# Transformer block with latent attention, Fourier mixing, convolution and routed experts

A Trainium2 kernel in Tile, and a series of changes to it. Each change is traced through the code, then its result is given.

The kernel normalises 1024 tokens and projects them with `mm3`, which sums three products of high and low F32R parts. It then forms latent attention, Fourier and convolution outputs, and the normalised rows of the output projection are stored in `h1_d`. A router assigns the rows to 32 experts, whose loop gathers rows into `gx`, runs `gate_up`, `hidden` and `down`, and scatters into `y_d`; a dynamic loop takes overflow blocks, and a last loop adds and normalises. Large SBUF tiles share the tags `W`, `H`, `L`, `O` and `M` with fixed slot counts, and PSUM has three `acc` and two `sm` tiles. The framework derives all semaphores from tracked reads and writes, while `manual_schedule` keeps TensorE in code order in the attention part and in the expert loop.

## The inputs

The reference program's inputs, by name, type and shape:

~~~text
x: float32 [1, 1024, 1024]
ln_in_g: float32 [1024]
ln_in_b: float32 [1024]
w_in: float32 [1, 1024, 1696]
g_q: float32 [1, 384]
g_kv: float32 [1, 256]
w_uq: float32 [1, 384, 8, 96]
w_ukv: float32 [1, 256, 8, 128]
w_conv: float32 [1, 3, 256]
w_out: float32 [1, 1024, 1024]
ln1_g: float32 [1, 1024]
ln1_b: float32 [1, 1024]
w_group: float32 [1, 1024, 4]
b_group: float32 [1, 4]
w_router: float32 [1, 1024, 4, 8]
b_router: float32 [1, 4, 8]
w_gate: float32 [1, 4, 8, 1024, 256]
w_up: float32 [1, 4, 8, 1024, 256]
w_down: float32 [1, 4, 8, 256, 1024]
ln2_g: float32 [1, 1024]
ln2_b: float32 [1, 1024]
~~~

## The kernel

This version passes the check below. Parts that the changes do not touch are left out, as marked.

~~~python
import numpy as np
from concourse import bass, mybir
F32 = mybir.dt.float32
F32R = mybir.dt.float32r
BF16 = mybir.dt.bfloat16
I32 = mybir.dt.int32
U32 = mybir.dt.uint32
AF = mybir.ActivationFunctionType
ALU = mybir.AluOpType
AX = mybir.AxisListType
PSUM = bass.MemoryType.PSUM
DRAM = bass.MemoryType.DRAM
P = 128
NTOK = 1024
D = 1024
NT = NTOK // P
KD = D // P
H = 8
QR = 384
KVR = 256
NE = 32
BLK = P
NOV = 15
EMPTY = 4096.0
ALPHA = 2.0 ** 0.25
SCALE = 96 ** -0.5
LN_EPS = 1e-5
RMS_EPS = 1e-6
RF = 4
NF = NTOK // RF
LEAD = 4
HOLD = 0
GA = 6
def constants():
    c = {}
    c["ident"] = np.eye(P, dtype=np.float32)
    inv = (1.0 / (np.float32(10000.0) ** (np.arange(0, 32, 2, dtype=np.float32) / np.float32(32)))).astype(np.float32)
    ang = (np.arange(NTOK, dtype=np.float32)[:, None] * inv[None, :]).astype(np.float32).astype(np.float64)
    cos, sin = np.cos(ang).T, np.sin(ang).T
    c["ropec"] = np.ascontiguousarray(np.tile(np.concatenate([cos, cos], 0), (4, 1)).astype(np.float32))
    c["ropes"] = np.ascontiguousarray(np.tile(np.concatenate([-sin, sin], 0), (4, 1)).astype(np.float32))
    b = np.arange(NF).reshape(2, P)
    k2 = np.arange(NF)
    ft = np.zeros((RF, P, 2, 2, NF))
    for k1 in range(RF):
        for be in range(2):
            m = (b[be][:, None] * (k1 + RF * k2)[None, :]) % NTOK
            ph = 2 * np.pi * m / NTOK
            ft[k1, :, be, 0] = np.cos(ph)
            ft[k1, :, be, 1] = -np.sin(ph)
    c["ft"] = ft.astype(np.float32).reshape(RF, P, 4 * NF)
    i = np.arange(64)
    th = 2 * np.pi * ((i[:, None] * i[None, :]) % 64) / 64
    bd = np.zeros((P, 2, P))
    for g in range(2):
        s = slice(64 * g, 64 * g + 64)
        bd[s, 0, s] = np.cos(th) / 256
        bd[s, 1, s] = np.sin(th) / 256
    c["bd"] = bd.astype(np.float32).reshape(P, 2 * P)
    c["negi"] = -np.eye(NT, dtype=np.float32)
    io = np.zeros((P, 214), np.float32)
    io[:, 0:128] = np.arange(P)[None]
    t = P * np.arange(NT)[None] - EMPTY + np.zeros((P, 1))
    io[:, 128:160] = np.concatenate([t, t, t, t + NTOK], 1)
    io[:, 160:192] = np.arange(P)[:, None]
    io[:, 192:199] = 128 * np.arange(1, 8)[None]
    io[:, 199:214] = np.arange(1, 1 + NOV)[None]
    c["io"] = io
    c["tri"] = (np.arange(P)[:, None] < np.arange(P)[None]).astype(np.float32)
    return c
def layout(i):
# ... lines 72 to 76 left out
    for j in range(2):
        for s in (1, 2, 0):
            lo = bc + 256 * s + 128 * j
            order.append(w[:, lo:lo + 128])
    z["wt"] = np.stack([t.reshape(KD, P, P).transpose(1, 0, 2).reshape(P, KD * P) for t in order])
    wpe = np.concatenate([w[:, 640:672], w[:, 656:672], w[:, 640:656]], 1)
    z["wpe"] = wpe.reshape(KD, P, 64).transpose(1, 0, 2).reshape(P, KD * 64)
    def col(v):
        return v.reshape(-1, P).T
# ... lines 86 to 90 left out
    def wqt(cols):
        return cols.reshape(3, P, P).transpose(1, 0, 2).reshape(P, 3 * P)
# ... lines 93 to 109 left out
def build(tc, nc, A, dbg=None, stop=None):
    import contextlib
    V, S, G, T = nc.vector, nc.scalar, nc.gpsimd, nc.tensor
    ctx = contextlib.ExitStack()
    cp = ctx.enter_context(tc.tile_pool(name="cp", bufs=1))
    tp = ctx.enter_context(tc.tile_pool(name="tp", bufs=1))
    sp = ctx.enter_context(tc.tile_pool(name="sp", bufs=2))
    dp = ctx.enter_context(tc.tile_pool(name="dp", bufs=1, space=DRAM))
    pp = ctx.enter_context(tc.tile_pool(name="pp", bufs=1, space=PSUM))
    SLOTS = {"W": 7, "H": 16, "L": 10, "O": 8, "M": 6}
    def dump(name, ap):
        if dbg and name in dbg:
            nc.sync.dma_start(A[name], ap)
    def f32(ap):
        return ap.bitcast(F32)
    def big(tag, name, dt=F32, shape=(P, 1024)):
        return tp.tile(list(shape), dt, name=name, tag=tag, bufs=SLOTS[tag])
    def acc(name="acc"):
        return pp.tile([P, 1024], F32, name=name, tag="acc", bufs=3)
    def sm(name="sm"):
        return pp.tile([P, 512], F32, name=name, tag="sm", bufs=2)
    def s2(name, shape=(P, 512)):
        return sp.tile(list(shape), F32, name=name, tag="s2", bufs=4)
    def qtile(name, dt=F32):
        return sp.tile([P, 512], dt, name=name, bufs=1)
    def split(src, hi, lo):
        S.activation(hi, src, AF.Copy)
        V.tensor_sub(lo, src, f32(hi))
    def mm3(out, lh, ll, rh, rl, start, stop):
        T.matmul(out, lh, rh, start=start, stop=False)
        T.matmul(out, lh, rl, start=False, stop=False)
        T.matmul(out, ll, rh, start=False, stop=stop)
    def view(v, **ns):
        ks = " ".join(ns)
        return v.rearrange(f"p ({ks}) -> p {ks}", **dict(list(ns.items())[1:]))
    def half(i):
        return slice(512 * i, 512 * i + 512)
    def tok(t):
        return slice(t * P, (t + 1) * P)
    ident = cp.tile([P, P], F32, name="ident")
    nc.scalar.dma_start(ident, A["ident"])
    vec = cp.tile([P, 43], F32, name="vec")
# ... lines 152 to 155 left out
    eps = cp.tile([P, 2], F32, name="eps")
    V.memset(eps[:, 0:1], LN_EPS)
    V.memset(eps[:, 1:2], RMS_EPS)
    ones = cp.tile([P, P], F32, name="ones")
    V.memset(ones, 1.0)
    bd = big("L", "bd", F32, (P, 2 * P))
    negi = cp.tile([NT, NT], F32, name="negi")
    ah_d = dp.tile([NTOK, D], F32, name="ah_d")
    pa_d = dp.tile([NTOK, D], F32, name="pa_d")
    h1_d = dp.tile([NTOK, D], F32, name="h1_d")
    y_d = dp.tile([2 * NTOK, D], F32, name="y_d")
    def stats(src):
        st = sp.tile([P, 2, 6], F32, name="st", bufs=4)
        for j in range(2):
            V.bn_stats(st[:, j], src[:, half(j)])
        mv = sp.tile([P, 2], F32, name="mv", bufs=4)
        V.bn_aggr(mv, st)
        rs = sp.tile([P, 1], F32, name="rs", bufs=4)
        S.activation(rs, mv[:, 1:2], AF.Sqrt, bias=eps[:, 0:1])
        V.reciprocal(rs, rs)
        return mv[:, 0:1], rs
    hh = [big("H", f"hh{k}", F32R) for k in range(KD)]
    hl = [big("H", f"hl{k}", F32R) for k in range(KD)]
    xt = [big("O", "xt") for t in range(NT)]
    wts = {}
    def load_w(j):
        n = 512 if j == "pe" else 1024
        raw = big("W", "wr", F32, (P, n))
        nc.sync.dma_start(raw, A["wpe"] if j == "pe" else A["wt"][j])
        wts[j] = [raw, n]
    def split_w(j):
        raw, n = wts[j]
        wh, wl = big("W", "wh", F32R, (P, n)), big("W", "wl", F32R, (P, n))
        split(raw, wh, wl)
        wts[j] = (wh, wl)
    for t in range(4):
        nc.sync.dma_start(xt[t], A["x"][tok(t)])
    for t in range(4, 6):
        nc.sync.dma_start(xt[t], A["x"][tok(t)])
    load_w(5)
    for t in range(6, 8):
        nc.sync.dma_start(xt[t], A["x"][tok(t)])
    load_w(6)
    ag, ab = big("M", "ag"), big("M", "ab")
    nc.sync.dma_start(ag, A["rows"][0:1].to_broadcast([P, D]))
    nc.sync.dma_start(ab, A["rows"][1:2].to_broadcast([P, D]))
    nc.scalar.dma_start(bd, A["bd"])
    nc.scalar.dma_start(negi, A["negi"])
    def ln_tile(t):
        mu, rs = stats(xt[t])
        if t % 2 == 0:
            V.tensor_scalar(xt[t], xt[t], mu, rs, op0=ALU.subtract, op1=ALU.mult)
        else:
            nb = sp.tile([P, 1], F32, name="nb")
            V.tensor_scalar(nb, mu, rs, -1.0, op0=ALU.mult, op1=ALU.mult)
            S.activation(xt[t], xt[t], AF.Identity, bias=nb, scale=rs)
    def scaled_residual(t):
        al = big("M", "al")
        G.tensor_tensor(al, xt[t], ag, ALU.mult)
        G.tensor_tensor(al, al, ab, ALU.add)
        nc.sync.dma_start(ah_d[tok(t)], al)
    def transp(hf_, k):
        ps = sm("tr")
        for j in range(4):
            T.transpose(ps[:, tok(j)], xt[4 * hf_ + j][:, tok(k)], ident)
        h = s2("hf")
        S.activation(h, ps, AF.Identity, bias=lnb[:, k:k + 1], scale=lng[:, k:k + 1])
        V.tensor_copy(hh[k][:, half(hf_)], h)
        V.tensor_sub(hl[k][:, half(hf_)], h, f32(hh[k][:, half(hf_)]))
    IP = {}
    def inproj_half(j, i):
        wh, wl = wts[j]
        m = 64 if j == "pe" else P
        if j not in IP:
            IP[j] = acc("ip")
        for k in range(KD):
            mm3(IP[j][:m, half(i)], wh[:, k * m:(k + 1) * m], wl[:, k * m:(k + 1) * m], hh[k][:, half(i)],
                hl[k][:, half(i)], k == 0, k == KD - 1)
    def inproj(j):
        for i in range(2):
            inproj_half(j, i)
        return IP[j]
    with tc.high_priority():
        for t in range(4):
            ln_tile(t)
    for k in range(KD):
        transp(0, k)
        if k == 1:
            split_w(5)
    for t in range(4, 8):
        ln_tile(t)
    inproj_half(5, 0)
    split_w(6)
    load_w(0)
    inproj_half(6, 0)
    for k in range(KD):
        transp(1, k)
    S.activation(ag, ag, AF.Copy, scale=ALPHA)
    S.activation(ab, ab, AF.Copy, scale=ALPHA)
    for t in range(NT):
        scaled_residual(t)
    inproj_half(5, 1)
    split_w(0)
    inproj_half(6, 1)
    load_w(1)
    oT = [None] * 4
    oh4, ol4 = {}, {}
    fu = []
    def fourier_in(ct, ps):
        fT = big("L", "fT")
        S.activation(fT, ps, AF.Copy)
        av = [big("L", "fa", F32, (P, 4, 256)) for _ in range(2)]
        for t in range(8):
            ps = sm("fc")
            T.matmul(ps[:, :256], fT[:, tok(t)], bd, start=True, stop=True)
            S.activation(av[t // 4][:, t % 4], ps[:, :256], AF.Copy)
        return av
    def butterfly(av):
        x02, x13 = (av[0][:, 0:2], av[1][:, 0:2]), (av[0][:, 2:4], av[1][:, 2:4])
# ... lines 275 to 278 left out
        G.tensor_tensor(pp_, x13[0], x13[1], ALU.add)
        G.tensor_tensor(m_, x02[0], x02[1], ALU.subtract)
        G.tensor_tensor(mm_, x13[0], x13[1], ALU.subtract)
        u = [big("M", "fu", F32, (P, 2, 2, 256)) for _ in range(2)]
        us = [u[0][:, 0], u[0][:, 1], u[1][:, 0], u[1][:, 1]]
        G.tensor_tensor(us[0], p_, pp_, ALU.add)
        G.tensor_tensor(us[2], p_, pp_, ALU.subtract)
        G.tensor_tensor(us[1][:, :, 0:128], m_[:, :, 0:128], mm_[:, :, 128:256], ALU.subtract)
        G.tensor_tensor(us[1][:, :, 128:256], m_[:, :, 128:256], mm_[:, :, 0:128], ALU.add)
        G.tensor_tensor(us[3][:, :, 0:128], m_[:, :, 0:128], mm_[:, :, 128:256], ALU.add)
        G.tensor_tensor(us[3][:, :, 128:256], m_[:, :, 128:256], mm_[:, :, 0:128], ALU.subtract)
        fu.append(us)
    ft = {}
    def load_ft(k1):
        ft[k1] = big("W", "ftab", F32, (P, 2, 2, NF))
        nc.sync.dma_start(ft[k1].rearrange("p a b n -> p (a b n)"), A["ft"][k1])
    def fourier_out(k1, ct):
        m = 2 + ct
        if k1 == 0:
            oh4[m], ol4[m] = big("O", "oFh", F32R), big("O", "oFl", F32R)
        hi, lo = (o.rearrange("p (k r) -> p r k", r=RF)[:, k1] for o in (oh4[m], ol4[m]))
        ps = sm("fy")
        n = 0
        for be in range(2):
            for ri in range(2):
                T.matmul(ps[:, :NF], fu[ct][k1][:, be, 128 * ri:128 * ri + 128], ft[k1][:, be, ri], start=n == 0,
                         stop=n == 3)
                n += 1
        S.activation(hi, ps[:, :NF], AF.Copy)
        V.tensor_sub(lo, ps[:, :NF], f32(hi))
    fa0 = fourier_in(0, IP[5])
    inproj_half(0, 0)
    fa1 = fourier_in(1, IP[6])
    inproj_half(0, 1)
    split_w(1)
    load_w(2)
    class Latent:
        def __init__(self, n):
            self.n, self.cf, self.sq = n, [], None
        def add(self, ps):
            c = big("O", "cf")
            V.tensor_copy(c, ps)
            s = big("O", "sq")
            S.activation(s, ps, AF.Square)
            if self.sq is not None:
                G.tensor_tensor(s, s, self.sq, ALU.add)
            self.sq = s
            self.cf.append(c)
        def norm(self):
            self.rst = big("O", "rst")
            for i in range(2):
                ps = sm("ms")
                T.matmul(ps, ones, self.sq[:, half(i)], start=True, stop=True)
                S.activation(self.rst[:, half(i)], ps, AF.Sqrt, bias=eps[:, 1:2], scale=1.0 / self.n)
                V.reciprocal(self.rst[:, half(i)], self.rst[:, half(i)])
        def done(self):
            out = []
            for c in self.cf:
                V.tensor_mul(c, c, self.rst)
                ch, cl = big("L", "ch", F32R), big("L", "cl", F32R)
                split(c, ch, cl)
                out.append((ch, cl))
            return out
    lkv, lq = Latent(KVR), Latent(QR)
    lkv.add(IP[0])
    inproj(1)
    lkv.add(IP[1])
    butterfly(fa0)
    split_w(2)
    load_w(3)
    inproj(2)
    lq.add(IP[2])
    lkv.norm()
    split_w(3)
    load_w(4)
    butterfly(fa1)
    inproj(3)
    lq.add(IP[3])
    ckv = lkv.done()
    split_w(4)
    load_w("pe")
    inproj(4)
    lq.add(IP[4])
    split_w("pe")
    load_w(7)
    ropek = [big("O", "ropek", F32, (32, 1024)) for _ in range(2)]
    nc.sync.dma_start(ropek[0], A["ropec"][0:32])
    nc.sync.dma_start(ropek[1], A["ropes"][0:32])
    inproj("pe")
    lq.norm()
    kr, k2 = big("O", "kr", F32, (32, 1024)), big("O", "k2", F32, (32, 1024))
    V.tensor_mul(kr, IP["pe"][0:32], ropek[0])
    V.tensor_mul(k2, IP["pe"][32:64], ropek[1])
    V.tensor_add(kr, kr, k2)
    S.activation(kr, kr, AF.Copy, scale=SCALE)
    krs = big("O", "krs")
    krh, krl = krs[0:32], krs[32:64]
    S.activation(krh.bitcast(F32R), kr, AF.Copy)
    V.tensor_sub(krl, kr, krh)
    split_w(7)
    load_w(8)
    cvs, cvy = {}, {}
    inproj(7)
    cvs[0] = big("O", "cs")
    S.activation(cvs[0], IP[7], AF.Copy)
    cq = lq.done()
    split_w(8)
    load_w(9)
    def conv_mid(j, ps):
        up = big("O", "up")
        V.tensor_mul(up, ps, cvs[j])
        y = big("O", "oC")
        V.tensor_scalar(y, up, wconv[:, 3 * j + 1:3 * j + 2], None, op0=ALU.mult)
        V.scalar_tensor_tensor(y[:, 1:], up[:, :NTOK - 1], wconv[:, 3 * j:3 * j + 1], y[:, 1:], op0=ALU.mult, op1=ALU.add)
        V.scalar_tensor_tensor(y[:, :NTOK - 1], up[:, 1:], wconv[:, 3 * j + 2:3 * j + 3], y[:, :NTOK - 1],
                               op0=ALU.mult, op1=ALU.add)
        cvy[j] = y
    def conv_out(j, ps):
        V.tensor_mul(cvy[j], ps, cvy[j])
        oh4[j], ol4[j] = big("O", "oCh", F32R), big("O", "oCl", F32R)
        split(cvy[j], oh4[j], ol4[j])
    inproj(8)
    conv_mid(0, IP[8])
    split_w(9)
    load_w(10)
    inproj(9)
    conv_out(0, IP[9])
    split_w(10)
    load_w(11)
    inproj(10)
    cvs[1] = big("O", "cs")
    S.activation(cvs[1], IP[10], AF.Copy)
    split_w(11)
    load_w(12)
    inproj(11)
    conv_mid(1, IP[11])
    split_w(12)
    def load_kv(name, tag):
        raw = big("W", name + "r")
        nc.sync.dma_start(raw, A[name])
        rv = raw.rearrange("p (a k c) -> p a k c", k=2, c=P if name == "wk" else 512)
        for k in range(2):
            G.tensor_scalar(rv[:, :, k], rv[:, :, k], gkv[:, k:k + 1], 0.0, op0=ALU.mult, op1=ALU.add)
        h_, l_ = big(tag, name + "h", F32R), big(tag, name + "l", F32R)
        split(raw, h_, l_)
        return h_, l_
    wvh, wvl = load_kv("wv", "W")
    wkh, wkl = load_kv("wk", "M")
    inproj(12)
    conv_out(1, IP[12])
    for n, (ch, cl) in enumerate(ckv + cq):
        dump(f"cn{n}", f32(ch))
    dump("kr", krh)
    dE = {n: big("H", n, F32R) for n in ("QE", "QEl", "KE", "KEl")}
    sets = []
    def new_set():
        d = {n: big("H", f"{n}{len(sets)}", F32R) for n in ("QO", "QOl", "KO", "KOl")}
        d.update(dE)
        sets.append(d)
    new_set()
    vv = [big("H", "v", F32, (P, 2, 512)) for _ in range(4)]
    def const_rows(d, e, zero, one, pe, kh, kl):
        for n in ("K" + e, "K" + e + "l", "Q" + e + "l"):
            G.memset(f32(d[n][zero]), 0.0)
        G.memset(f32(d["K" + e][one]), 1.0)
        V.tensor_copy(d["K" + e][pe], kh)
        V.tensor_copy(d["K" + e + "l"][pe], kl)
    def qw(j):
        raw = qtile("wqr")[:, :3 * P]
        nc.sync.dma_start(raw, A["wq"][j])
        for k in range(3):
            G.tensor_scalar(raw[:, tok(k)], raw[:, tok(k)], gq[:, k:k + 1], 0.0, op0=ALU.mult, op1=ALU.add)
        wh, wl = qtile("wqh", F32R)[:, :3 * P], qtile("wql", F32R)[:, :3 * P]
        split(raw, wh, wl)
        return wh, wl
    def qproj(w):
        ps = acc("qp")
        for i in range(2):
            for k in range(3):
                mm3(ps[:, half(i)], w[0][:, tok(k)], w[1][:, tok(k)], cq[k][0][:, half(i)], cq[k][1][:, half(i)],
                    k == 0, k == 2)
        return ps
    def qnope(hp, ps):
        d = sets[hp % 2]
        S.activation(d["QE"][0:64], ps[0:64], AF.Copy)
        V.tensor_sub(d["QEl"][0:64], ps[0:64], f32(d["QE"][0:64]))
        S.activation(d["QO"][64:128], ps[64:128], AF.Copy)
        V.tensor_sub(d["QOl"][64:128], ps[64:128], f32(d["QO"][64:128]))
    pes = []
    swap = [(i + 16) % 32 for i in range(32)]
    ropes = {}
    def qpe(ps):
        r1, r2 = big("W", "r1"), big("W", "r2")
        V.tensor_mul(r1, ps, ropes["c"])
        V.stream_shuffle(r2, ps, swap)
        V.tensor_mul(r2, r2, ropes["s"])
        G.tensor_tensor(r1, r1, r2, ALU.add)
        rh, rl = big("M", "rh", F32R), big("M", "rl", F32R)
        split(r1, rh, rl)
        pes.append((rh, rl))
    def place_pe(hp):
        d = sets[hp % 2]
        rh, rl = pes[hp // 2]
        b = 64 * (hp % 2)
        S.activation(d["QE"][64:96], f32(rh[b:b + 32]), AF.Copy)
        V.tensor_copy(d["QEl"][64:96], f32(rl[b:b + 32]))
        if hp == 0:
            G.tensor_copy(d["QO"][0:32], rh[b + 32:b + 64])
        else:
            S.activation(d["QO"][0:32], f32(rh[b + 32:b + 64]), AF.Copy)
        V.tensor_copy(d["QOl"][0:32], f32(rl[b + 32:b + 64]))
    def kproj(hp):
        ps = acc("kp")
        for i in range(2):
            for k in range(2):
                ks = slice(hp * 256 + k * P, hp * 256 + (k + 1) * P)
                mm3(ps[:, half(i)], wkh[:, ks], wkl[:, ks], ckv[k][0][:, half(i)], ckv[k][1][:, half(i)], k == 0, k == 1)
        return ps
    def knope(hp, ps):
        d = sets[hp % 2]
        for n, r in (("KE", slice(0, 64)), ("KO", slice(64, 128))):
            S.activation(d[n][r], ps[r], AF.Copy, scale=SCALE)
            V.scalar_tensor_tensor(d[n + "l"][r], ps[r], SCALE, f32(d[n][r]), op0=ALU.mult, op1=ALU.subtract)
    def rows(h):
        if h % 2 == 0:
            return slice(0, 104), slice(96, 128), slice(96, 104)
        return slice(0, 128), slice(32, 64), slice(32, 40)
    def operands(h):
        d = sets[(h // 2) % 2]
        e = "E" if h % 2 == 0 else "O"
        return d["Q" + e], d["Q" + e + "l"], d["K" + e], d["K" + e + "l"]
    mxs = {}
    def max_tile(h, t):
        q, _, k, _ = operands(h)
        r, z, m = rows(h)
        if t == 0:
            G.memset(f32(q[z]), 0.0)
            mxs[h] = sp.tile([P, NT], F32, name="mx")
        ps = acc("mp")
        for i in range(2):
            T.matmul(ps[:, half(i)], q[r, tok(t)], k[r, half(i)], start=True, stop=True)
        V.tensor_reduce(mxs[h][:, t:t + 1], ps, AX.X, ALU.max)
    def max_rows(h):
        q = operands(h)[0]
        m = rows(h)[2]
        ps = sm("mt")
        T.transpose(ps[0:NT, 0:P], mxs[h], ident)
        V.tensor_tensor(q[m].rearrange("r (t j) -> r t j", t=NT),
                        negi[:, :, None].to_broadcast([NT, NT, P]),
                        ps[0:NT, None, 0:P].to_broadcast([NT, NT, P]), ALU.mult)
    def vproj(t):
        ps = acc("vp")[:, 0:512] if t == 7 else sm("vp")
        for k in range(2):
            mm3(ps, ckv[k][0][:, tok(t)], ckv[k][1][:, tok(t)], wvh[:, half(k)], wvl[:, half(k)], k == 0, k == 1)
        S.activation(vv[t // 2][:, t % 2], ps, AF.Copy)
    pvs, prob, ssums = {}, {}, {}
    def score(h, t):
# ... lines 536 to 538 left out
        for i in range(2):
            mm3(ps[:, half(i)], k[r, tok(t)], kl[r, tok(t)], q[r, half(i)], ql[r, half(i)], True, True)
        p = big("W", "p")
        S.activation(p, ps, AF.Exp)
        prob[h, t] = p
        if t == 1:
# ... lines 545 to 548 left out
    def pv(h, t):
        if t == 0:
            pvs[h] = sm("pv")
        p = prob.pop((h, t))
        for i in range(2):
            T.matmul(pvs[h][64 * i:64 * i + 64], vv[t // 2][:, t % 2, 64 * h:64 * h + 64], p[:, half(i)],
                     start=t == 0, stop=t == NT - 1)
    def finish(h):
# ... lines 557 to 559 left out
        num, rec = s2("num"), s2("rec")
        S.activation(num, pvs[h], AF.Copy)
        S.activation(rec, dn, AF.Copy)
        for i in range(2):
            V.reciprocal(rec[:, 256 * i:256 * i + 256], rec[:, 256 * i:256 * i + 256])
        if h % 2 == 0:
            oT[h // 2] = big("O", "oM")
        o = oT[h // 2][64 * (h % 2):64 * (h % 2) + 64]
        for i in range(2):
            hs = slice(64 * i, 64 * i + 64)
# ... lines 570 to 575 left out
    order.enter_context(tc.manual_schedule(engines={mybir.EngineType.PE}))
    qpe(qproj(w1))
    w0 = qw(0)
    const_rows(sets[0], "E", slice(96, 128), slice(96, 104), slice(64, 96), krh, krl)
    knope(0, kproj(0))
    for t in range(2):
        vproj(t)
    qnope(0, qproj(w0))
    const_rows(sets[0], "O", slice(32, 64), slice(32, 40), slice(0, 32), krh, krl)
    w2 = qw(5)
    load_ft(0)
    load_ft(1)
    for t in range(2, 4):
        vproj(t)
    qpe(qproj(w2))
    for t in range(4, 6):
        vproj(t)
    for k1 in range(RF):
        if k1 >= 2:
            load_ft(k1)
        for ct in range(2):
            fourier_out(k1, ct)
    for t in range(6, 8):
        vproj(t)
    place_pe(0)
    quads = {}
    def chunk(d, c, g):
        return d.rearrange("(t p) n -> p t n", p=P)[:, 4 * g:4 * g + 4, 256 * c:256 * c + 256]
    def load_quad(c, g):
        quads[c, g] = big("W", "aq", F32, (P, 4, 256))
        nc.sync.dma_start(quads[c, g], chunk(ah_d, c, g))
    def load_woa(c):
        raw = big("W", "woar")
        nc.sync.dma_start(raw, A["woa"][c])
        wh, wl = big("H", "woah", F32R), big("H", "woal", F32R)
        split(raw, wh, wl)
        return view(wh, m=4, n=256), view(wl, m=4, n=256)
    def early_pair(w, c, q):
        ps = sm("ep")
        for j in range(2):
            for m in range(4):
                ts = tok(2 * q + j)
                mm3(ps[:, 256 * j:256 * j + 256], oh4[m][:, ts], ol4[m][:, ts], w[0][:, m], w[1][:, m], m == 0, m == 3)
        x = quads[c, q // 2][:, 2 * (q % 2):2 * (q % 2) + 2]
        V.tensor_add(x, ps.rearrange("p (j n) -> p j n", j=2), x)
    wa = load_woa(0)
    load_quad(0, 0)
    for c in range(4):
        wa_next = load_woa(c + 1) if c < 3 else None
        for q in range(4):
            n = 4 * c + q
            if n < 15:
                load_quad((n + 1) // 4, (n + 1) % 4 // 2) if n % 2 else None
            early_pair(wa, c, q)
            if q % 2:
                nc.sync.dma_start(chunk(pa_d, c, q // 2), quads.pop((c, q // 2)))
            if 2 <= n < 10:
                max_tile(0, n - 2)
            if n == 11:
                max_rows(0)
        wa = wa_next
    new_set()
    const_rows(sets[1], "O", slice(32, 64), slice(32, 40), slice(0, 32), sets[0]["KO"][0:32], sets[0]["KOl"][0:32])
    woh, wol, wraw = [None] * KD, [None] * KD, [None] * KD
    def load_wo(m):
        wraw[m] = big("M", "wor")
        nc.sync.dma_start(wraw[m], A["wo"][m])
    def split_wo(m):
        woh[m], wol[m] = big("H", f"woh{m}", F32R), big("H", f"wol{m}", F32R)
        split(wraw[m], woh[m], wol[m])
    MAXES = [{0: (0,), 1: (1,), 2: (2,), 3: (3, 4), 4: (5,), 5: (6, 7)}, {3: (0, 1), 4: (2, 3), 5: (4, 5), 6: (6, 7)}]
    wn = None
# ... lines 648 to 688 left out
    io = cp.tile([P, 214], F32, name="io")
# ... lines 690 to 695 left out
    SO = big("W", "SO", BF16, (P, NT, 2, P))
# ... lines 697 to 699 left out
    brt = cp.tile([P, 36], F32, name="brt")
    nc.sync.dma_start(brt, A["br"].to_broadcast([P, 36]))
    wcs = cp.tile([P, 36], F32, name="wcs")
    lg = cp.tile([P, NT, 40], F32, name="lg")
    V.memset(lg[:, :, 36:40], -3.0e38)
    oh, ol, al = {}, {}, {}
    def kept(shape, name, dt=F32):
        return cp.tile([P] + list(shape), dt, name=name)
    def bc(ap, *shape):
        return ap.to_broadcast([P] + list(shape))
    OH = view(qtile("wqr"), c=2, t=NT, g=4, e=8)
# ... lines 711 to 724 left out
        def __init__(self, name, n=1024):
            self.t, self.n, self.c = (big("W", name) if n > 512 else s2(name)), 0, n
        def __call__(self, *shape):
            n = int(np.prod(shape))
            v = self.t[:, self.n:self.n + n]
            self.n += n
            assert self.n <= self.c, (self.n, shape)
            return v if len(shape) == 1 else view(v, **{f"a{i}": k for i, k in enumerate(shape)})
    def router_constants():
        ps = sm("rb")
        wb = view(s2("wb")[:, :KD * 36], k=KD, c=36)
        V.tensor_tensor(wb, wr, l1b[:, :, None].to_broadcast([P, KD, 36]), ALU.mult)
        V.tensor_tensor(wr, wr, l1g[:, :, None].to_broadcast([P, KD, 36]), ALU.mult)
        red = s2("red")
        for n, w in enumerate((wb, wr)):
            V.tensor_reduce(red[:, 36 * n:36 * n + 36], w.rearrange("p k c -> p c k"), AX.X, ALU.add)
        T.matmul(ps[:, 0:72], ones, red[:, 0:72], start=True, stop=True)
        V.tensor_add(brt, ps[:, 0:36], brt)
        V.tensor_copy(wcs, ps[:, 36:72])
    def load_al(t):
        al[t] = big("M", "al2")
        nc.sync.dma_start(al[t], pa_d[tok(t)])
    def split_o(t, ms):
        if 0 in ms:
            oo = big("W", "oo", F32R, (P, 2, 4, P))
            oh[t], ol[t] = oo[:, 0], oo[:, 1]
        for m in ms:
            S.activation(oh[t][:, m], oT[m][:, tok(t)], AF.Copy)
            V.tensor_sub(ol[t][:, m], oT[m][:, tok(t)], f32(oh[t][:, m]))
    def op_part(ps, t, m, i, first, last):
        mm3(ps[:, half(i)], oh[t][:, m], ol[t][:, m], woh[m][:, half(i)], wol[m][:, half(i)], first, last)
    class Token:
        def __init__(self, t):
            self.t = t
        def half(self, i):
            x = al[self.t]
            if i == 0:
                self.st = sp.tile([P, 2, 6], F32, name="st", bufs=4)
            V.tensor_add(x[:, half(i)], self.ps[i][:, half(i)], x[:, half(i)])
            V.bn_stats(self.st[:, i], x[:, half(i)])
        def norm(self):
            t, x = self.t, al[self.t]
            mv = sp.tile([P, 2], F32, name="mv", bufs=4)
            V.bn_aggr(mv, self.st)
            rs = self.rs = sp.tile([P, 1], F32, name="rs", bufs=4)
            S.activation(rs, mv[:, 1:2], AF.Sqrt, bias=eps[:, 0:1])
            V.reciprocal(rs, rs)
            nb = self.nb = sp.tile([P, 1], F32, name="nbm", bufs=4)
# ... lines 773 to 775 left out
            for e, c in ((G, slice(0, cut)), (V, slice(cut, D))):
                if c.start < D:
                    S.activation(h1[:, c], x[:, c], AF.Identity, bias=nb, scale=rs)
                    e.tensor_tensor(h1[:, c], h1[:, c], g1[:, c], ALU.mult)
                    e.tensor_tensor(h1[:, c], h1[:, c], b1[:, c], ALU.add)
            self.stored = nc.sync.dma_start(h1_d[tok(t)], h1)
            dump(f"h1{t}", h1)
        def transpose(self, qs=(0, 1)):
            if qs[0] == 0:
                self.xT = big("W", "xT", F32, (P, KD, P))
            for q in qs:
                ps = sm("xtr")
                for k in range(4):
                    T.transpose(ps[:, tok(k)], al[self.t][:, tok(4 * q + k)], ident)
                S.activation(self.xT[:, 4 * q:4 * q + 4], view(ps, k=4, c=P), AF.Copy)
        def logits(self, qs=(0, 1)):
            if qs[0] == 0:
                self.lg = sm("lg")[:, :36]
            ps = self.lg
            for k in range(4 * qs[0], 4 * qs[-1] + 4):
                T.matmul(ps, self.xT[:, k], wr[:, k], start=k == 0, stop=k == KD - 1)
# ... lines 797 to 844 left out
    def keep_scale(out, ix):
        V.tensor_tensor(out, ix[:, 1], ix[:, 0], ALU.subtract)
        V.tensor_scalar(out, out, -ALPHA / NTOK, ALPHA, op0=ALU.mult, op1=ALU.add)
    def combine_weights():
        s = Scratch("cw", 512)
        ex, gs, m1 = s(NT, 5), s(NT), s(NT)
        V.tensor_tensor(ex[:, :, 0:4], lg[:, :, 32:36], bc(top[:, 0, :, 0:1], NT, 4), ALU.subtract)
        V.tensor_tensor(ex[:, :, 4], top[:, 1, :, 1], top[:, 1, :, 0], ALU.subtract)
        S.activation(ex, ex, AF.Exp)
        V.tensor_reduce(gs, ex[:, :, 0:4], AX.X, ALU.add)
        V.tensor_scalar(m1, ex[:, :, 4], 1.0, None, op0=ALU.add)
        V.tensor_tensor(m1, m1, gs, ALU.mult)
        V.reciprocal(wts_[:, 0], m1)
        V.tensor_tensor(wts_[:, 1], wts_[:, 0], ex[:, :, 4], ALU.mult)
        parts, rest = s(3, 2 * NT), s(2 * NT)
        pb = view(s(3 * NT).bitcast(BF16), k=3, n=2 * NT)
        w = wts_.rearrange("p c t -> p (c t)")
        for k in range(3):
            V.tensor_copy(pb[:, k], w if k == 0 else rest)
            V.tensor_copy(parts[:, k], pb[:, k])
            if k < 2:
                V.tensor_tensor(rest, w if k == 0 else rest, parts[:, k], ALU.subtract)
        tv = [view(s2("tv").bitcast(BF16), t=NT, k=4, e=NE) for c in range(2)]
        ps = sm("tab")[:, :3 * NE]
        for c in range(2):
            for k in range(3):
                V.tensor_tensor(tv[c][:, :, k], OHf[:, c], bc(parts[:, k, c * NT:(c + 1) * NT][:, :, None], NT, NE),
                                ALU.mult)
            for t in range(NT):
                T.matmul(ps, SO[:, t, c], tv[c][:, t, 0:3].rearrange("p k e -> p (k e)"), start=c + t == 0, stop=c + t == NT)
        V.tensor_reduce(cw, ps.rearrange("p (k e) -> p e k", k=3), AX.X, ALU.add)
        keep_scale(cz, idx)
    def slot_rows(so, key, c):
        for t in range(NT):
            V.tensor_scalar(so[:, t], iorow, key[:, c, t:t + 1], None, op0=ALU.is_equal)
    STAGES = [[(Token.transpose, 2), (Token.logits, 6), (Token.choose, 6), (Token.place, 11), (Token.table, 14)],
# ... lines 881 to 883 left out
    FT = 3
# ... lines 885 to 905 left out
    TAIL = {1: lambda: pv(H - 1, 6), 3: lambda: pv(H - 1, 7), 9: lambda: finish(H - 1)}
# ... lines 907 to 942 left out
    def overflow_counts():
# ... lines 944 to 959 left out
        V.tensor_scalar(nov, end[:, NE - 1:NE], 1.0, None, op0=ALU.max)
        V.tensor_tensor(ovn, end, ovn, ALU.subtract)
        ovx, ove_f = s3(NOV, NE), s3(NOV)
        V.tensor_tensor(ovx, bc(end[:, None, :], NOV, NE), bc(n16[:, :, None], NOV, NE), ALU.is_lt)
# ... lines 964 to 1002 left out
    WTAGS = ["L"] * 8 + ["H"] * 16
    SPLITS = (0, 1, 2, 3, 4, 5)
    OVB = 4
    POOLLO = (1, 4)
    wcount = [0]
    def wtile(name):
        n = wcount[0]
        wcount[0] += 1
        return big(WTAGS[n % len(WTAGS)], name)
    EW, xe, scat = {}, {}, []
    def load_e(b, src, js=range(6)):
        EW[b] = [wtile("we") for _ in range(6)]
        fetch(b, src, js)
    def fetch(b, src, js=range(6), eng=nc.sync):
        for j in js:
            n, o = ("wgu", 1024 * j) if j < 4 else ("wd", 1024 * (j - 4))
            eng.dma_start(EW[b][j], src(n, slice(o, o + 1024)))
    def static_src(e):
        return lambda n, s: A[n][e][:, s]
    def dynamic_src(e):
        return lambda n, s: A[n][bass.ds(e, 1), :, s].rearrange("o p c -> p (o c)")
    def gather(b, g, idx):
        G.indirect_dma_start(out=g, out_offset=None, in_=h1_d, in_offset=bass.IndirectOffsetOnAxis(ap=idx, axis=0),
                             bounds_check=NTOK - 1, oob_is_err=False)
    ES = {}
    def split_e(b, j):
        if j not in SPLITS:
            ES[b, j] = EW[b][j], None
            return
        wh, wl = (big("W" if j == 4 else "O", n, F32R) for n in ("eh", "el"))
        S.activation(wh, EW[b][j], AF.Copy)
        (G if j in POOLLO else V).tensor_tensor(wl, EW[b][j], f32(wh), ALU.subtract)
        ES[b, j] = wh, wl
    def xtrans(b, g):
        xh, xl = big("W", "xe", F32R), big("W", "xe", F32R)
        for q in range(2):
            ps = sm("xtr")
            for k in range(4):
                T.transpose(ps[:, tok(k)], g[:, tok(4 * q + k)], ident)
            cps = S.activation(xh[:, half(q)], ps, AF.Copy)
            V.tensor_sub(xl[:, half(q)], ps, f32(xh[:, half(q)]))
        xe[b] = xh, xl
        return cps
    def emm(out, x, w, ks, cs, start, stop):
        mm3(out, x[0][:, ks], x[1][:, ks], w[0][:, cs], w[1][:, cs], start, stop)
    def gate_up(b):
        ps = acc("gu")
        for k in range(KD):
            emm(ps[:, 0:512], xe[b], ES[b, k // 2], tok(k), half(k % 2), k == 0, k == KD - 1)
        return ps
    def hidden(ps, w):
        sh = s2("sh")
        S.activation(sh[:, 0:256], ps[:, 0:256], AF.Silu)
        V.scalar_tensor_tensor(sh[:, 256:512], ps[:, 256:512], w, sh[:, 0:256], op0=ALU.mult, op1=ALU.mult)
        return sh[:, 256:512]
    HT = {}
    def htrans(b, hd):
        ps = sm("htr")
        for k in range(2):
            T.transpose(ps[:, tok(k)], hd[:, tok(k)], ident)
        hT = sp.tile([P, 512], F32R, name="hT", tag="s2", bufs=4)
        S.activation(hT[:, :256], ps[:, :256], AF.Copy)
        V.tensor_sub(hT[:, 256:], ps[:, :256], f32(hT[:, :256]))
        HT[b] = hT
    def down(b, g, z, idx):
        hT = HT.pop(b)
        ps = acc("dn")
        for i in range(2):
            for k in range(2):
                emm(ps[:, half(i)], (hT[:, 0:256], hT[:, 256:512]), ES[b, 4 + k], tok(k), half(i), k == 0, k == 1)
        y = big("M", "ye")
        V.scalar_tensor_tensor(y, g, z, ps, op0=ALU.mult, op1=ALU.add)
        return G.indirect_dma_start(out=y_d, out_offset=bass.IndirectOffsetOnAxis(ap=idx, axis=0), in_=y, in_offset=None,
                                    bounds_check=2 * NTOK - 1, oob_is_err=False)
    def column(t, b):
        return t[:, b:b + 1]
    NS = NE + 1
    stat = [(column(ig, b), column(isc, b), column(cw, b), column(cz, b)) for b in range(NE)]
    stat.append((idxo[:, 0, 0:1], idxo[:, 1, 0:1], column(cwo, 0), column(czo, 0)))
    gx = []
    for b in range(4):
        load_e(b, static_src(b), range(HOLD) if b == 3 else range(6))
        if b == 1:
            for i in range(GA):
                gx.append(big("M" if i < 4 else "L", f"gx{i}"))
                S.activation(gx[i], eps[:, 0:1].to_broadcast([P, D]), AF.Copy, scale=0.0)
    for b in range(GA):
        gather(b, gx[b], stat[b][0])
    with tc.manual_schedule(engines={mybir.EngineType.PE}):
        with tc.issue_after(tk[NT - 1].last.ins):
            combine_weights()
        with tc.issue_after(xtrans(0, gx[0]).ins):
            fetch(3, static_src(3), range(HOLD, 6), nc.scalar)
        for b in range(4, NE):
            load_e(b, static_src(b))
        for j in range(4):
            split_e(0, j)
        for b in range(NS + 1):
            if b < NS:
                ps = gate_up(b)
            if b > 0:
                split_e(b - 1, 4)
                split_e(b - 1, 5)
            if b < NS:
                hd = hidden(ps, stat[b][2])
            if b + 1 < NS:
                xtrans(b + 1, gx[(b + 1) % GA])
            if b > 0:
                st = down(b - 1, gx[(b - 1) % GA], stat[b - 1][3], stat[b - 1][1])
                for o in scat:
                    tc.declare_no_dep(st.ins, o.ins, reason="distinct rows")
                scat.append(st)
            if b + GA - 1 < NS and b > 0:
                gather(b + GA - 1, gx[(b + GA - 1) % GA], stat[b + GA - 1][0])
# ... lines 1117 to 1127 left out
            if b == OVB + 3:
                ereg = nc.sync.value_load(ove[0:1, 0:1], min_val=0, max_val=NE - 1)
                load_e(NE, dynamic_src(ereg))
    g2, b2 = big("L", "g2"), big("L", "b2")
    nc.sync.dma_start(g2, A["rows"][4:5].to_broadcast([P, D]))
    nc.sync.dma_start(b2, A["rows"][5:6].to_broadcast([P, D]))
    n_ov = nc.values_load(nov[0:1, 0:1], min_val=0, max_val=NOV)
    with tc.For_i(1, n_ov, 1) as i:
        e = nc.sync.value_load(ove[0:1, bass.ds(i, 1)], min_val=0, max_val=NE - 1)
        EW["ov"] = [big("L", "we") for j in range(6)]
        fetch("ov", dynamic_src(e))
        ci, cf = sp.tile([P, 2], I32, name="ci"), sp.tile([P, 2], F32, name="cf")
        for j in range(2):
            V.tensor_copy(ci[:, j:j + 1], idxo[:, j, bass.ds(i, 1)])
        V.tensor_copy(cf[:, 0:1], cwo[:, bass.ds(i, 1)])
        V.tensor_copy(cf[:, 1:2], czo[:, bass.ds(i, 1)])
        gather("ov", gx[0], ci[:, 0:1])
        xtrans("ov", gx[0])
        for j in range(4):
            split_e("ov", j)
        htrans("ov", hidden(gate_up("ov"), cf[:, 0:1]))
        for j in (4, 5):
            split_e("ov", j)
        down("ov", gx[0], cf[:, 1:2], ci[:, 1:2])
    for t in range(NT):
        y0, y1, r = big("H", "fy0"), big("H", "fy1"), big("O", "fr")
        nc.sync.dma_start(y0, y_d[tok(t)])
        nc.sync.dma_start(y1, y_d[tok(NT + t)])
        sc = sp.tile([P, 4], F32, name="sc", bufs=4)
        V.scalar_tensor_tensor(r, y0, 1.0, y1, op0=ALU.mult, op1=ALU.add, accum_out=sc[:, 0:1])
        V.tensor_scalar(sc[:, 1:2], sc[:, 0:1], -1.0 / D, None, op0=ALU.mult)
        junk = acc("junk")
        S.activation(junk, r, AF.Square, bias=sc[:, 1:2], accum_out=sc[:, 2:3])
        S.activation(sc[:, 3:4], sc[:, 2:3], AF.Sqrt, bias=eps[:, 0:1], scale=1.0 / D)
        V.reciprocal(sc[:, 3:4], sc[:, 3:4])
        V.scalar_tensor_tensor(r, r, sc[:, 1:2], g2, op0=ALU.add, op1=ALU.mult)
        V.scalar_tensor_tensor(r, r, sc[:, 3:4], b2, op0=ALU.mult, op1=ALU.add)
        nc.sync.dma_start(A["out"][tok(t)], r)
    ctx.close()
def kernel(**inputs):
# ... lines 1168 to 1173 left out
    for name, a in arrays.items():
        aps[name] = nc.dram_tensor(name, a.shape, mybir.dt.from_np(a.dtype), kind="ExternalInput").ap()
    aps["out"] = nc.dram_tensor("out", (NTOK, D), F32, kind="ExternalOutput").ap()
# ... lines 1177 to 1181 left out
~~~

## The check

Each version is built for the chip and then run in the instruction-level simulator with its race detector on. The run must end, and the outputs must be finite and agree with the reference within bounds. A version can fail by a data race (a PSUM bank conflict among them), a semaphore race, a deadlock, NaN or inf, wrong values, a read of memory that it has not written, or a refusal by the build. The simulator fills memory that was never written with NaN and refuses most reads of bytes that still belong to an earlier tile. Tile gives a tile its slot at its first write; tiles of one tag take their slots in the order in which the code first writes them, while other ready work may be reordered; a deadlock over slots is found when the kernel is built.

## Change 1, to the kernel above

~~~diff
--- before.py
+++ after.py
@@ -29,7 +29,7 @@
 RF = 4
 NF = NTOK // RF
 LEAD = 4
-HOLD = 0
+HOLD = 2
 GA = 6
 def constants():
     c = {}
~~~

Raising `HOLD` from 0 to 2 moves the first two fetches for `EW[3]` to the sync queue in the early loop, leaving four on the scalar queue. Two things are to be checked: whether the two `fetch` ranges write each tile of `EW[3]` exactly once, and whether the first writes of `EW[3]` in tag `H` come in an order whose slot releases can all happen.

`load_e` takes six tiles for `EW[3]` and, with `range(HOLD) if b == 3 else range(6)`, fetches `j` = 0 and 1 on the sync queue. `fetch(3, static_src(3), range(HOLD, 6), nc.scalar)` fetches `j` = 2 to 5 into the same `EW[3]`. Each DMA fills a whole tile of 1024 columns, so the six tiles are written once each.

`WTAGS` puts `EW[1][2:6]`, `EW[2]` and `EW[3]` in `H`: 4 + 6 + 6 = 16 tiles for 16 slots. The scalar `fetch` stands before `for b in range(4, NE)`, so `EW[3][2:6]` precede `EW[5][2:6]` in first-write order. The 16 slots come from `vv` and the second set's `QO`, `QOl`, `KO` and `KOl`, eight tiles together, and from the output-projection tiles `woh` and `wol`, four each. The reader of `woh` and `wol`, `op_part`, feeds the rows of `h1_d`, which `gather` reads and `xtrans(0, gx[0])` transposes, and that chain needs no expert weight.

From there, a tile of expert `b + 4` needs a release such as the split of the same `j` of expert `b`, whose weights stand earlier in the order. All slot waits can be met.

Verdict: it passes the check.

Result: the version passed the check.

## Change 2, on top of change 1

~~~diff
--- before.py
+++ after.py
@@ -29,7 +29,7 @@
 RF = 4
 NF = NTOK // RF
 LEAD = 4
-HOLD = 2
+HOLD = 3
 GA = 6
 def constants():
     c = {}
@@ -258,8 +258,7 @@
     split_w(0)
     inproj_half(6, 1)
     load_w(1)
-    oT = [None] * 4
-    oh4, ol4 = {}, {}
+    oT = [None] * 8
     fu = []
     def fourier_in(ct, ps):
         fT = big("L", "fT")
@@ -293,10 +292,9 @@
         ft[k1] = big("W", "ftab", F32, (P, 2, 2, NF))
         nc.sync.dma_start(ft[k1].rearrange("p a b n -> p (a b n)"), A["ft"][k1])
     def fourier_out(k1, ct):
-        m = 2 + ct
-        if k1 == 0:
-            oh4[m], ol4[m] = big("O", "oFh", F32R), big("O", "oFl", F32R)
-        hi, lo = (o.rearrange("p (k r) -> p r k", r=RF)[:, k1] for o in (oh4[m], ol4[m]))
+        if oT[6 + ct] is None:
+            oT[6 + ct] = big("O", "oF")
+        ov = oT[6 + ct].rearrange("p (k r) -> p r k", r=RF)
         ps = sm("fy")
         n = 0
         for be in range(2):
@@ -304,8 +302,7 @@
                 T.matmul(ps[:, :NF], fu[ct][k1][:, be, 128 * ri:128 * ri + 128], ft[k1][:, be, ri], start=n == 0,
                          stop=n == 3)
                 n += 1
-        S.activation(hi, ps[:, :NF], AF.Copy)
-        V.tensor_sub(lo, ps[:, :NF], f32(hi))
+        S.activation(ov[:, k1], ps[:, :NF], AF.Copy)
     fa0 = fourier_in(0, IP[5])
     inproj_half(0, 0)
     fa1 = fourier_in(1, IP[6])
@@ -377,7 +374,7 @@
     V.tensor_sub(krl, kr, krh)
     split_w(7)
     load_w(8)
-    cvs, cvy = {}, {}
+    cvs = {}
     inproj(7)
     cvs[0] = big("O", "cs")
     S.activation(cvs[0], IP[7], AF.Copy)
@@ -392,17 +389,13 @@
         V.scalar_tensor_tensor(y[:, 1:], up[:, :NTOK - 1], wconv[:, 3 * j:3 * j + 1], y[:, 1:], op0=ALU.mult, op1=ALU.add)
         V.scalar_tensor_tensor(y[:, :NTOK - 1], up[:, 1:], wconv[:, 3 * j + 2:3 * j + 3], y[:, :NTOK - 1],
                                op0=ALU.mult, op1=ALU.add)
-        cvy[j] = y
-    def conv_out(j, ps):
-        V.tensor_mul(cvy[j], ps, cvy[j])
-        oh4[j], ol4[j] = big("O", "oCh", F32R), big("O", "oCl", F32R)
-        split(cvy[j], oh4[j], ol4[j])
+        oT[4 + j] = y
     inproj(8)
     conv_mid(0, IP[8])
     split_w(9)
     load_w(10)
     inproj(9)
-    conv_out(0, IP[9])
+    V.tensor_mul(oT[4], IP[9], oT[4])
     split_w(10)
     load_w(11)
     inproj(10)
@@ -425,7 +418,7 @@
     wvh, wvl = load_kv("wv", "W")
     wkh, wkl = load_kv("wk", "M")
     inproj(12)
-    conv_out(1, IP[12])
+    V.tensor_mul(oT[5], IP[12], oT[5])
     for n, (ch, cl) in enumerate(ckv + cq):
         dump(f"cn{n}", f32(ch))
     dump("kr", krh)
@@ -585,19 +578,23 @@
     w2 = qw(5)
     load_ft(0)
     load_ft(1)
-    for t in range(2, 4):
+    for t in range(2, 5):
         vproj(t)
     qpe(qproj(w2))
-    for t in range(4, 6):
+    for t in range(5, 8):
         vproj(t)
     for k1 in range(RF):
         if k1 >= 2:
             load_ft(k1)
         for ct in range(2):
             fourier_out(k1, ct)
-    for t in range(6, 8):
-        vproj(t)
     place_pe(0)
+    oh4, ol4 = [big("O", "oh4", F32R) for _ in range(4)], []
+    for m in range(4):
+        S.activation(oh4[m], oT[4 + m], AF.Copy)
+        lo = oT[4 + m].bitcast(F32R)
+        V.tensor_sub(lo, oT[4 + m], f32(oh4[m]))
+        ol4.append(lo)
     quads = {}
     def chunk(d, c, g):
         return d.rearrange("(t p) n -> p t n", p=P)[:, 4 * g:4 * g + 4, 256 * c:256 * c + 256]
@@ -632,6 +629,8 @@
             if 2 <= n < 10:
                 max_tile(0, n - 2)
             if n == 11:
+                warm = sp.tile([P, 1], F32, name="warm", bufs=1)
+                S.activation(warm, eps[:, 0:1], AF.Exp)
                 max_rows(0)
         wa = wa_next
     new_set()
@@ -1080,7 +1079,7 @@
     stat = [(column(ig, b), column(isc, b), column(cw, b), column(cz, b)) for b in range(NE)]
     stat.append((idxo[:, 0, 0:1], idxo[:, 1, 0:1], column(cwo, 0), column(czo, 0)))
     gx = []
-    for b in range(4):
+    for b in range(NE):
         load_e(b, static_src(b), range(HOLD) if b == 3 else range(6))
         if b == 1:
             for i in range(GA):
@@ -1093,8 +1092,6 @@
             combine_weights()
         with tc.issue_after(xtrans(0, gx[0]).ins):
             fetch(3, static_src(3), range(HOLD, 6), nc.scalar)
-        for b in range(4, NE):
-            load_e(b, static_src(b))
         for j in range(4):
             split_e(0, j)
         for b in range(NS + 1):
~~~

It keeps the Fourier and convolution outputs in `oT[4:8]` and splits them later, regroups `vproj`, adds a `warm` Exp, sets `HOLD` to 3 and issues the `load_e` calls of `for b in range(4, NE)` early. Two things are to be checked: whether `EW[3][3:6]` can get `H` slots after the first writes of later experts' tiles, and whether the in-place `lo` and `oh4` keep `O` within eight slots.

The loop `for b in range(NE)` now stands before the scalar `fetch`, so in `H` the first writes of `EW[3][3:6]` come behind those of `EW[31]`. Ahead of `EW[7][5]` stand `EW[1][2:6]`, `EW[2]`, `EW[3][0:3]`, `EW[5][2:6]`, `EW[6]` and `EW[7][0:5]`: 4 + 6 + 3 + 4 + 6 + 5 = 28. Splits release `EW[1][2:6]`, `EW[2][0:5]` and `EW[3][0:3]`, 12 tiles, so 16 remain and `EW[7][5]` waits.

`gate_up(3)` looks up `ES[3, 3]`, so `split_e(3, 3)` is traced before iteration 3's `split_e(b - 1, 5)`. Both first-write `O` tiles. Hence `EW[2][5]` waits behind `split_e(3, 3)`, that waits for `EW[3][3]`, that stands behind `EW[7][5]`, and that needs a slot such as `EW[2][5]`'s. Experts 4 to 7 are split later still. `L` stops equally at `EW[8][0]`: `gx[4]`, `gx[5]`, `EW[4]` and `EW[5][0:2]` hold its ten slots.

In `O`, `oT[4:8]` and four `oh4` make eight, since `lo` is a bitcast of `oT[4 + m]`; that place holds. The circle through `H` remains.

Verdict: it deadlocks.

Result: the version deadlocked.

~~~text
DeadlockException: Deadlock detected!
Tile we_4434 (needed by I-4440, InstDMACopy from kernel.py::1018) is waiting for a slot of tag 'L' of pool 'tp' (bufs=10); all of that tag's slots are held by gx4_4361, gx5_4363, we_4386, we_4387, we_4388, we_4389, we_4390, we_4391, we_4398, we_4399.
Tile we_4427 (needed by I-4433, InstDMACopy from kernel.py::1018) is waiting for a slot of tag 'H' of pool 'tp' (bufs=16); all of that tag's slots are held by we_4370, we_4400, we_4401, we_4402, we_4403, we_4410, we_4411, we_4412, we_4413, we_4414, we_4415, we_4422, we_4423, we_4424, we_4425, we_4426.
If the tiles on a line above must be live at the same time, raise bufs= for their tag or give some of them another tag.
  line 1174, in kernel: with tile.TileContext(nc, schedule_with_timeline_sim=True) as tc:
~~~

## Change 3, on top of change 1

~~~diff
--- before.py
+++ after.py
@@ -29,7 +29,7 @@
 RF = 4
 NF = NTOK // RF
 LEAD = 4
-HOLD = 2
+HOLD = 6
 GA = 6
 def constants():
     c = {}
~~~

Raising `HOLD` from 2 to 6 puts all six fetches for `EW[3]` on the sync queue in the early loop, leaving the later scalar-queue `fetch` an empty range. Two things are to be checked: whether the sync queue's waits for `H` slots depend only on work that can finish without later sync DMAs, and whether every tile of `EW[3]` is written before `split_e(3, j)` reads it.

With `HOLD` = 6 the early loop issues all six DMAs of `EW[3]` on the sync queue, in code order after those of `EW[2]` and before those of `EW[4]`. The first expert tiles in `H` are `EW[1][2:6]`, `EW[2]` and `EW[3]`, 4 + 6 + 6 = 16 tiles for 16 slots. Those slots return from `woh` and `wol`, four tiles each, read by `op_part`, and from `vv` and the second set's `QO`, `QOl`, `KO` and `KOl`, eight tiles together, read in the attention by `pv` and `score`. The inputs of `op_part`, and of the adds in `Token.half` that read its sums, come from DMAs issued earlier, such as those of `load_wo` and `load_al`. The next `H` tiles, `EW[5][2:6]`, follow splits of `EW[1][2:6]`, which use loaded data and the `O` and `W` slots that `gate_up` and `down` give back. No link of this chain needs a later sync DMA.

`range(HOLD, 6)` is `range(6, 6)`, so the scalar `fetch` issues nothing, while its `with` line still evaluates `xtrans(0, gx[0])` and sets `xe[0]`. `load_e` writes `j` = 0 to 3 from `wgu` and `j` = 4 and 5 from `wd`, each a full tile. `split_e(3, j)` reads `EW[3][j]` and is ordered behind that tile's DMA.

Verdict: it passes the check.

Result: the version passed the check.

## Change 4, on top of change 3

~~~diff
--- before.py
+++ after.py
@@ -29,7 +29,7 @@
 RF = 4
 NF = NTOK // RF
 LEAD = 4
-HOLD = 6
+HOLD = 3
 GA = 6
 def constants():
     c = {}
~~~

Lowering `HOLD` from 6 to 3 leaves three fetches for `EW[3]` in the early loop and moves the other three to the scalar queue behind `xtrans(0, gx[0])`. Two things are to be checked: whether `EW[3][3:6]` take their `H` slots ahead of the tiles of `EW[5]`, and whether the scalar-queue DMAs wait only on releases that earlier work provides.

`EW[5]` takes the tile counts 30 to 35; modulo 24 the first two fall in `L` and `EW[5][2:6]` in `H`. `EW[3]` lies wholly in `H`. The early loop writes `EW[1][2:6]`, `EW[2]` and `EW[3][0:3]` there, 4 + 6 + 3 = 13 tiles. `fetch(3, static_src(3), range(HOLD, 6), nc.scalar)` adds `EW[3][3:6]` and stands before `for b in range(4, NE)`. That makes 16 first writes for 16 slots, all ahead of `EW[5][2:6]`.

The three scalar DMAs are held by `issue_after` behind the last copy of `xtrans(0, gx[0])`. The Trainium skill's page "DMA: Bandwidth & Descriptors" says that a DMA's semaphore wait is done by the issuing sequencer, so an unmet wait would hold ScalarE's later work. That copy depends on `gather(b, gx[b], stat[b][0])` for `b` = 0, which reads `h1_d`. The rows of `h1_d` follow `op_part`, and `op_part` follows `pv` through `oT`. The readers of `vv`, of the second set's `QO`, `QOl`, `KO` and `KOl`, and of `woh` and `wol` have therefore finished, and three slots are free without any later ScalarE instruction.

Verdict: it passes the check.

Result: the version passed the check.

## Change 5, to the kernel above

~~~diff
--- before.py
+++ after.py
@@ -632,6 +632,8 @@
             if 2 <= n < 10:
                 max_tile(0, n - 2)
             if n == 11:
+                warm = sp.tile([P, 1], F32, name="warm", bufs=1)
+                S.activation(warm, eps[:, 0:1], AF.Exp)
                 max_rows(0)
         wa = wa_next
     new_set()
@@ -1080,7 +1082,7 @@
     stat = [(column(ig, b), column(isc, b), column(cw, b), column(cz, b)) for b in range(NE)]
     stat.append((idxo[:, 0, 0:1], idxo[:, 1, 0:1], column(cwo, 0), column(czo, 0)))
     gx = []
-    for b in range(4):
+    for b in range(NE):
         load_e(b, static_src(b), range(HOLD) if b == 3 else range(6))
         if b == 1:
             for i in range(GA):
@@ -1093,8 +1095,6 @@
             combine_weights()
         with tc.issue_after(xtrans(0, gx[0]).ins):
             fetch(3, static_src(3), range(HOLD, 6), nc.scalar)
-        for b in range(4, NE):
-            load_e(b, static_src(b))
         for j in range(4):
             split_e(0, j)
         for b in range(NS + 1):
~~~

It adds an Exp into a new `warm` tile before `max_rows(0)` and extends the early `load_e` loop to all `NE` experts, ahead of the scalar-queue `fetch` for `EW[3]`. Two things are to be checked: whether `warm` reads only written data and disturbs no live tile, and whether the first writes in tag `H` come in an order that lets every slot wait be met.

`warm` is an `sp` tile under its own name with `bufs=1`, so it takes no slot of another tag. `S.activation(warm, eps[:, 0:1], AF.Exp)` reads the column that `V.memset(eps[:, 0:1], LN_EPS)` filled. This place holds.

`HOLD` is 0, so the early loop allocates `EW[3]` without writing it and goes on to `EW[31]`; the scalar `fetch` writes `EW[3]` only afterwards. In `H`, `EW[1][2:6]`, `EW[2]`, `EW[5][2:6]`, `EW[6]` and `EW[7][0:5]` come before `EW[7][5]`: 4 + 6 + 4 + 6 + 5 = 25. Splits release `EW[1][2:6]` and `EW[2][0:5]`, nine tiles, so all 16 slots are held.

`gate_up(3)` looks up `ES[3, 0]`, so `split_e(3, 0)` is traced before iteration 3's `split_e(b - 1, 5)`, and both first-write `O` tiles. `EW[2][5]` thus waits behind `split_e(3, 0)`, that for `EW[3][0]`, that behind `EW[7][5]`, and that for a slot such as `EW[2][5]`'s. Experts 4 to 7 are split later. `L` stops at `EW[8][0]`, its ten slots held by `gx[4]`, `gx[5]`, `EW[4]` and `EW[5][0:2]`. Nothing can move.

Verdict: it deadlocks.

Result: the version deadlocked.

~~~text
DeadlockException: Deadlock detected!
Tile we_4437 (needed by I-4443, InstDMACopy from kernel.py::1021) is waiting for a slot of tag 'L' of pool 'tp' (bufs=10); all of that tag's slots are held by gx4_4367, gx5_4369, we_4389, we_4390, we_4391, we_4392, we_4393, we_4394, we_4401, we_4402.
Tile we_4430 (needed by I-4436, InstDMACopy from kernel.py::1021) is waiting for a slot of tag 'H' of pool 'tp' (bufs=16); all of that tag's slots are held by we_4376, we_4403, we_4404, we_4405, we_4406, we_4413, we_4414, we_4415, we_4416, we_4417, we_4418, we_4425, we_4426, we_4427, we_4428, we_4429.
If the tiles on a line above must be live at the same time, raise bufs= for their tag or give some of them another tag.
  line 1177, in kernel: with tile.TileContext(nc, schedule_with_timeline_sim=True) as tc:
~~~

## Change 6, to the kernel above

~~~diff
--- before.py
+++ after.py
@@ -585,10 +585,10 @@
     w2 = qw(5)
     load_ft(0)
     load_ft(1)
-    for t in range(2, 4):
+    for t in range(2, 5):
         vproj(t)
     qpe(qproj(w2))
-    for t in range(4, 6):
+    for t in range(5, 8):
         vproj(t)
     for k1 in range(RF):
         if k1 >= 2:
~~~

The two `vproj` loops around `qpe(qproj(w2))` now cover tiles 2 to 4 and 5 to 7, while the later loop over 6 and 7 stays. Two things are to be checked: whether `vv[3]` holds the right values, with all its writes ordered before `pv` reads it, and whether the `sm` and `acc` slots are released in step with the fixed PE order.

`vproj(6)` and `vproj(7)` now run twice, once before the `fourier_out` loop and once after it; tiles 0 to 5 run once. Each run issues two `mm3` calls into its own PSUM tile, with `start` true at `k == 0`, so the second run adds nothing to the first. `ckv`, `wvh` and `wvl` are unchanged between the runs, and the last reader of `wvh` and `wvl` stays the last `vproj(7)`. `S.activation(vv[t // 2][:, t % 2], ps, AF.Copy)` therefore writes the same values into `vv[3]` again. `pv` is traced later, so its matmuls wait for both writes.

In code order the `sm` tiles are those of `vproj` 2, 3, 4, 5 and 6, eight of `fourier_out`, and `vproj(6)` again. Two slots serve them: each new tile needs the reads of a tile that holds one of the two to be done, and those reads need no later matmul. The `acc` tiles from here are `qproj(w2)` and `vproj(7)` twice, three tiles for three slots; older ones are freed by the reads in `qpe`, `knope` and `qnope`. TensorE's fixed order never waits for a matmul behind it.

Verdict: it passes the check.

Result: the version passed the check.
